# A change to a kernel

A Trainium2 kernel in raw Bass. Each change is traced through the code before it is run; then its result is given, and at the end why.

## The inputs

From the reference program:

~~~python
D_MODEL = 1024
BATCH = 1
SEQ = 512
DEPTH = 1
DEC_BATCH = 8
DEC_SEQ = 16
PAST_LEN = 1024
CHUNK = 64
CONV_W = 4
LRU_WIDTH = 1024
LRU_HEADS = 8
LRU_BLOCK = LRU_WIDTH // LRU_HEADS
LRU_C = 8.0
D_INNER = 2 * D_MODEL
SSD_HEAD_DIM = 64
SSD_HEADS = D_INNER // SSD_HEAD_DIM
SSD_GROUPS = 4
HEADS_PER_GROUP = SSD_HEADS // SSD_GROUPS
D_STATE = 128
SSD_CONV_DIM = D_INNER + 2 * SSD_GROUPS * D_STATE
N_BRANCH = 2
FFN_DIM = 2816
EPS = 1e-6
IN_COLS = 2 * LRU_WIDTH + D_INNER + SSD_CONV_DIM + SSD_HEADS + N_BRANCH * D_MODEL
kernel_name = 'hybrid_rglru_ssd_macaron_stream_step'
~~~

The reference program's inputs, by name, type and shape:

~~~text
x_prompt: float32 [1, 512, 1024]
x_sample: float32 [8, 16, 1024]
state_lru_conv: float32 [1, 8, 3, 1024]
state_lru_h: float32 [1, 8, 1024]
state_ssd_conv: float32 [1, 8, 3, 3072]
state_ssd_h: float32 [1, 8, 32, 64, 128]
norm_ffn1_g: float32 [1, 1024]
ffn1_w_up: float32 [1, 1024, 5632]
ffn1_w_down: float32 [1, 2816, 1024]
norm_mix_g: float32 [1, 1024]
w_in: float32 [1, 1024, 9248]
b_gate: float32 [1, 2048]
lru_conv_w: float32 [1, 4, 1024]
lru_conv_b: float32 [1, 1024]
lru_w_rg: float32 [1, 8, 128, 128]
lru_b_rg: float32 [1, 1024]
lru_w_ig: float32 [1, 8, 128, 128]
lru_b_ig: float32 [1, 1024]
lru_lambda: float32 [1, 1024]
ssd_conv_w: float32 [1, 4, 3072]
ssd_conv_b: float32 [1, 3072]
ssd_dt_bias: float32 [1, 32]
ssd_A_log: float32 [1, 32]
ssd_D: float32 [1, 32]
ssd_norm_g: float32 [1, 2048]
w_br_lru: float32 [1, 1024, 1024]
w_br_ssd: float32 [1, 2048, 1024]
w_out: float32 [1, 1024, 1024]
norm_ffn2_g: float32 [1, 1024]
ffn2_w_up: float32 [1, 1024, 5632]
ffn2_w_down: float32 [1, 2816, 1024]
norm_final_g: float32 [1024]
~~~

## The kernel

This version passes the check below. Parts that the changes do not touch are left out, as marked.

~~~python
from contextlib import ExitStack
import concourse.bass as bass
from concourse import mybir
F32 = mybir.dt.float32
F32R = mybir.dt.float32r
ACT = mybir.ActivationFunctionType
ALU = mybir.AluOpType
P = 128
D_MODEL = 1024
SEQ, DEC_B, DEC_L = 512, 8, 16
TOK = SEQ + DEC_B * DEC_L
HALF = TOK // 2
KT = D_MODEL // P
NT = TOK // P
FFN = 2816
FFN_GROUPS = [8, 8, 6]
HEADS, HD, NS = 32, 64, 128
GROUPS, HPG = 4, 8
PAIRS = HPG // 2
D_INNER = 2048
CONV_TILES = KT + 24
COL_GATE, COL_Z, COL_XBC, COL_DT, COL_MIX = 1024, 2048, 4096, 7168, 7200
HIST = 3
EXT_P = HIST + SEQ
EXT = EXT_P + DEC_B * (HIST + DEC_L)
TAIL = HIST * (1 + DEC_B)
# ... lines 27 to 34 left out
U_DT, O_DT = U_LRU + 2 * KT - 1, O_LRU + 2 * KT - 1
GRP_UNITS, GRP_OUTS = 18, 30
UG_Z, UG_MIX, UG_BR = 6, 10, 14
OG_Z = 6
OG_MIX = (10, 13, 20, 21)
OG_OLD, OG_NEW = (11, 14), (16, 18)
OG_BR = 22
U_GRP, O_GRP = U_DT + 2, O_DT + 2
U_MRG, O_MRG = U_GRP + GROUPS * GRP_UNITS, O_GRP + GROUPS * GRP_OUTS
O_TAIL, TAIL_OUTS = O_MRG + KT, 5
U_OUT, O_OUT = U_MRG + KT, O_TAIL + TAIL_OUTS
U_FFN2, O_FFN2 = U_OUT + KT, O_OUT + KT
# ... lines 47 to 51 left out
SQ_FFN1, SQ_MIX, SQ_GRP, SQ_FFN2 = 0, KT, 2 * KT, 2 * KT + GROUPS * SQG
XN_FFN1, XN_MIX, XN_GRP, XN_FFN2 = 0, KT, 2 * KT, 2 * KT + GROUPS * PAIRS
# ... lines 54 to 66 left out
SEMAPHORES = """const xin0 xin1 xin2 xin3 xin4 params w_in0 w_in1 w_hi_done w_lo_done out_ready out_free
# ... lines 68 to 70 left out
h0_in0 h0_in1 hs_step hs_out hp_mm hp_cp hp_out yz acc_zero gate_th gate_out gate_in0 gate_in1 mg_b mg_v yl_hi_done yl_lo_done
mh_done ml_done reload tails_out gfin fin_a fin_v y_dma""".split()
def feature_tile(buf, i):
    return buf[:, bass.ds(i, 1), :].rearrange("p o n -> p (o n)")
# ... lines 75 to 78 left out
def layer(nc, x_prompt, x_sample, state_lru_conv, state_lru_h, state_ssd_conv, state_ssd_h,
# ... lines 80 to 82 left out
          w_br_lru, w_br_ssd, w_out, norm_ffn2_g, ffn2_w_up, ffn2_w_down, norm_final_g,
          y_prompt, y_sample, lru_conv_p, lru_h_p, ssd_conv_p, ssd_h_p,
          lru_conv_s, lru_h_s, ssd_conv_s, ssd_h_s):
    ctx = ExitStack()
    with ctx:
        def sb(stack, name, shape, dt=F32):
            return stack.enter_context(nc.sbuf_tensor(name, shape, dt))
        s = {n: ctx.enter_context(nc.semaphore(n)) for n in SEMAPHORES}
        resid = sb(ctx, "resid", [P, KT, TOK])
        act_hi = sb(ctx, "act_hi", [P, KT, TOK], F32R)
        act_lo = sb(ctx, "act_lo", [P, KT, TOK], F32R)
# ... lines 94 to 104 left out
        lam_t = sb(ctx, "lam_t", [P, 8, KT])
        lru_c = sb(ctx, "lru_c", [P, KT])
        tail = sb(ctx, "tail", [P, CONV_TILES, TAIL])
        h0_lru = sb(ctx, "h0_lru", [P, KT, DEC_B])
        h_tail = sb(ctx, "h_tail", [P, KT, 1 + DEC_B])
        head_vec = sb(ctx, "head_vec", [HEADS, 4])
        eps_col = sb(ctx, "eps_col", [P, 1])
        ln_col = sb(ctx, "ln_col", [P, 1])
        squares = sb(ctx, "squares", [P, 2, TOK])
        rstd = sb(ctx, "rstd", [P, TOK])
        rtmp = sb(ctx, "rtmp", [P, TOK])
        rvar = sb(ctx, "rvar", [P, TOK])
        with ExitStack() as sc:
            x_rows = sb(sc, "x_rows", [P, NT, D_MODEL])
            hist_rows = sb(sc, "hist_rows", [DEC_B * HIST, CONV_TILES * P])
            h0_rows = sb(sc, "h0_rows", [DEC_B, D_MODEL])
            vec_rows = sb(sc, "vec_rows", [P, 2, P])
        with ExitStack() as sc:
            h_hi = sb(sc, "h_hi", [P, 8, TOK], F32R)
            h_lo = sb(sc, "h_lo", [P, 8, TOK], F32R)
            ff_t = sb(sc, "ff_t", [P, TOK])
            ff_a = sb(sc, "ff_a", [P, TOK])
            ff_h = sb(sc, "ff_h", [P, TOK])
            tail_rows = sb(sc, "tail_rows", [TAIL, CONV_TILES * P])
            htail_rows = sb(sc, "htail_rows", [1 + DEC_B, D_MODEL])
            g_fin = sb(sc, "g_fin", [P, D_MODEL])
            y_out = sb(sc, "y_out", [P, 2, D_MODEL])
            fin = sb(sc, "fin", [P, 8, NT])
        y_sq = squares[:, :, 0:512]
# ... lines 134 to 145 stand in the diff
        da_hr = sb(mix, "da_hr", [P, NT, HEADS], F32R)
        da_lo = sb(mix, "da_lo", [P, NT, HEADS])
        dd_col = sb(mix, "dd_col", [P, NT, HEADS])
        e_tot = sb(mix, "e_tot", [P, NT - 1, HEADS])
        with ExitStack() as sc:
            dt_x, dt_e, dt_w, dt_l, dt_row, da_row, keep, e_row = (
                sb(sc, n, [HEADS, TOK]) for n in
                ("dt_x", "dt_e", "dt_w", "dt_l", "dt_row", "da_row", "keep", "e_row"))
            with ExitStack() as lru:
                w_gates = sb(lru, "w_gates", [P, 2, P])
                xc, t_r, t_i, l_a, l_t2, l_a2, l_u, g_2, g_q, g_t, h_seq = (
                    sb(lru, n, [P, TOK]) for n in
                    ("xc", "t_r", "t_i", "l_a", "l_t2", "l_a2", "l_u", "g_2", "g_q", "g_t", "h_seq"))
                l_ah = sb(lru, "l_ah", [P, DEC_B])
        e_g = sb(mix, "e_g", [HPG, TOK])
# ... lines 161 to 164 left out
        with ExitStack() as sc:
            lmat = sb(sc, "lmat", [P, HPG, P])
            cbm = sb(sc, "cbm", [P, P])
            b_tok = sb(sc, "b_tok", [P, P])
            xd = sb(sc, "xd", [P, HPG, HD])
            xdd = sb(sc, "xdd", [P, HPG, HD])
            ht = sb(sc, "ht", [P, HPG, HD])
            b_seq = sb(sc, "b_seq", [P, DEC_B, NS])
            h0_t = sb(sc, "h0_t", [P, 2, DEC_B, NS])
            es = sb(sc, "es", [P, PAIRS * P])
            y_t = sb(sc, "y_t", [P, PAIRS, P])
            hp_rows = sb(sc, "hp_rows", [P, PAIRS, NS])
            h0_a = sb(sc, "h0_a", [P, 2, DEC_B, NS])
            with ExitStack() as dc:
                m_hi = sb(dc, "m_hi", [P, HPG, P], F32R)
                m_lo = sb(dc, "m_lo", [P, HPG, P], F32R)
            h0_b = sb(sc, "h0_b", [P, 2, DEC_B, NS])
        h0 = (h0_a, h0_b)
        with ExitStack() as sc:
            yn_hi = sb(sc, "yn_hi", [P, PAIRS, TOK], F32R)
            yn_lo = sb(sc, "yn_lo", [P, PAIRS, TOK], F32R)
# ... lines 186 to 190 left out
        gate_spill = nc.dram_tensor("gate_spill", [KT, P, 2 * TOK], F32, kind="Internal").ap()
        gate_buf = (rtmp[:, :], ext[:, HIST:HIST + TOK], ext[:, HIST:HIST + TOK], rtmp[:, :])
        def v(col, n=1):
            return vec[:, bass.ds(col, n)]
# ... lines 195 to 208 left out
        def _(sp):
            def load(k, base, per, i, src, nk=KT, wide=False):
                side = (base + k) % 2
                if not (isinstance(i, int) and base + per * i + k < 2):
                    sp.wait_ge(s["w_lo_done"], per * i + (base + k - 1))
                dst = w_raw[:, side, 0:nk, :]
                if wide:
                    dst = w_raw[:, side, :, :].rearrange("p (k two) c -> p k (two c)", two=2)
                sp.dma_start(dst, src).then_inc(s[f"w_in{side}"], 16)
            def cols(w, c, k0=0, nk=KT, width=P):
                return w[k0 * P:(k0 + nk) * P, bass.ds(c, width)].rearrange("(k p) c -> p k c", p=P)
            def load_ffn(u, o, ci, w_up, w_down, first):
                tile0 = 0
                for gi, n, uu, _, _, ud, _ in ffn_plan(u, o, ci):
                    start = 0
                    if first and gi == 0:
                        for k in range(2):
                            load(k, 0, 2, 0, cols(w_up, k * FFN))
                        start = 1
                    with sp.Fori(start, n) as i:
                        for k in range(2):
                            load(k, uu, 2, i, cols(w_up, i * P + (tile0 * P + k * FFN)))
                    with sp.Fori(0, KT // 2) as i:
                        for k in range(2):
                            load(k, ud, 2, i, cols(w_down, i * (2 * P) + k * P, tile0, n), n)
                    tile0 += n
            for t in range(NT):
                src = x_prompt[0, t * P:(t + 1) * P, :] if t < NT - 1 else x_sample.rearrange("b l d -> (b l) d")
                sp.dma_start(x_rows[:, t, :], src).then_inc(s[f"xin{t}"], 16)
            load_ffn(*FFNS[0], True)
            with sp.Fori(0, KT - 1) as j:
                for k in range(2):
                    load(k, U_LRU, 2, j, cols(W_IN, j * P + k * COL_GATE))
            for k, c in enumerate(((KT - 1) * P, COL_DT, (KT - 1) * P + COL_GATE)):
                load(k, U_LRU, 2, KT - 1, cols(W_IN, c))
            with sp.Fori(0, GROUPS) as g:
                for k in range(PAIRS):
                    load(k, U_GRP, GRP_UNITS, g, cols(W_IN, g * 512 + (COL_XBC + k * P)))
                for k in range(2):
                    load(4 + k, U_GRP, GRP_UNITS, g, cols(W_IN, g * P + (COL_XBC + D_INNER + k * 512)))
                for k in range(PAIRS):
                    load(UG_Z + k, U_GRP, GRP_UNITS, g, cols(W_IN, g * 512 + (COL_Z + k * P)))
                for f in range(4):
                    m, kind = divmod(f, 2)
                    load(UG_MIX + f, U_GRP, GRP_UNITS, g, cols(W_IN, g * 256 + (COL_MIX + kind * D_MODEL + m * P)))
# ... lines 254 to 267 stand in the diff
            load_ffn(*FFNS[1], False)
            for t in range(NT):
                sp.wait_ge(s["out_free"], O_FIN + t + 1)
                dst = y_prompt[0, t * P:(t + 1) * P, :] if t < NT - 1 else y_sample.rearrange("b l d -> (b l) d")
                sp.dma_start(dst, y_out[:, t % 2, :]).then_inc(s["y_dma"], 16)
                if t < NT - 1:
                    sp.wait_ge(s["y_dma"], 16 * (t + 1))
            sp.wait_ge(s["y_dma"], 16 * NT)
        @block.gpsimd
        def _(pool):
            steps = [0]
            def chain(ins):
                steps[0] += 1
                ins.then_inc(s["const"], 1)
                pool.wait_ge(s["const"], steps[0])
            chain(pool.memset(ident[:, :], 0.0))
# ... lines 284 to 306 left out
            pool.dma_start(x_spill, resid[:, :, :].rearrange("p k t -> p (k t)")).then_inc(s["spill"], 16)
# ... lines 308 to 310 left out
            def history(n, c):
                pool.wait_ge(s["conv"], n * 7 + 1)
                dst = ext[:, EXT_P:EXT].rearrange("p (b c) -> p b c", b=DEC_B)[:, :, 0:HIST]
                src = tail[:, bass.ds(c, 1), HIST:TAIL].rearrange("p o (b w) -> p (o b) w", b=DEC_B)
                pool.tensor_copy(dst, src).then_inc(s["hist_in"], 1)
            def last_rows(n, c):
                pool.wait_ge(s["ext_in"], n * 3 + 3)
                dst = tail[:, bass.ds(c, 1), :].rearrange("p o w -> p (o w)")
                pool.tensor_copy(dst[:, 0:HIST], ext[:, SEQ:EXT_P]).then_inc(s["tail_in"], 1)
                src = ext[:, EXT_P:EXT].rearrange("p (b c) -> p b c", b=DEC_B)[:, :, DEC_L:DEC_L + HIST]
                pool.tensor_copy(dst[:, HIST:TAIL].rearrange("p (b w) -> p b w", b=DEC_B), src).then_inc(s["tail_in"], 1)
                pool.wait_ge(s["tail_in"], n * 2 + 2)
            def lru_front(j):
                pool.wait_ge(s["gates_mm"], j + 1)
                pool.dma_start(w_gates[:, 0, :], lru_w_rg[0, bass.ds(j, 1)].rearrange("o i j -> i (o j)")).then_inc(s["wg_in"], 16)
                pool.dma_start(w_gates[:, 1, :], lru_w_ig[0, bass.ds(j, 1)].rearrange("o i j -> i (o j)")).then_inc(s["wg_in"], 16)
                history(j, j)
                last_rows(j, j)
            def lru_tails(j):
                pool.wait_ge(s["lru_v"], j * LV + LV_SCAN)
                dst = h_tail[:, bass.ds(j, 1), :].rearrange("p o b -> p (o b)")
# ... lines 332 to 334 left out
            with pool.Fori(0, KT - 1) as j:
# ... lines 336 to 342 left out
            with pool.Fori(0, GROUPS) as g:
                pool.wait_ge(s["out_free"], g * GRP_OUTS + O_GRP)
                pool.dma_start(e_g[:, :], e_spill[bass.ds(g * HPG, HPG), :]).then_inc(s["eg_in"], 16)
                with nc.allow_non_contiguous_dma(reason="one number per head"):
                    pool.dma_start(d_g[:, :], ssd_D[0, bass.ds(g * HPG, HPG)].rearrange("(h o) -> h o", o=1)).then_inc(s["eg_in"], 16)
                pool.memset(ht[:, :, :], 0.0).then_inc(s["ht_zero"], 1)
                def load_state(qq):
                    for a in range(2):
                        pool.dma_start(h0[qq][:, a, :, :], h_src[bass.ds(g * PAIRS + (2 * qq + a), 1)].rearrange(
# ... lines 352 to 358 left out
                for t in range(NT):
                    if t > 0:
                        pool.wait_ge(s["ssd_p"], g * SP_GRP + (SP * (t - 1) + SP_SEG))
                    le = le_mask[:, t // (NT - 1), :].unsqueeze(1).to_broadcast([P, HPG, P])
                    for part, dst in ((da_hr, m_hi), (da_lo, m_lo)):
                        col = part[:, t, bass.ds(g * HPG, HPG)]
                        if part is da_hr:
                            col = col.bitcast(F32)
                        pool.tensor_tensor(dst[:, :, :], col.unsqueeze(2).to_broadcast([P, HPG, P]), le,
                                           ALU.mult).then_inc(s["m_built"], 1)
                pool.wait_ge(s["ssd_p"], g * SP_GRP + (SP * (NT - 1) + SP_SEG))
                load_state(1)
                pool.wait_ge(s["ssd_a"], g * (SA * NT) + (SA * (NT - 1) + SA_BT))
                pool.tensor_tensor(b_seq[:, :, :], b_tok[:, :].unsqueeze(1).to_broadcast([P, DEC_B, NS]),
                                   seq_mask[:, :].unsqueeze(2).to_broadcast([P, DEC_B, NS]),
                                   ALU.mult).then_inc(s["bseq"], 1)
# ... lines 375 to 380 stand in the diff
            pool.dma_start(lru_conv_p[0, 0], tail_rows[0:HIST, 0:D_MODEL]).then_inc(s["tails_out"], 16)
            pool.dma_start(ssd_conv_p[0, 0], tail_rows[0:HIST, D_MODEL:]).then_inc(s["tails_out"], 16)
            pool.dma_start(lru_conv_s[0].rearrange("b w c -> (b w) c"), tail_rows[HIST:TAIL, 0:D_MODEL]).then_inc(s["tails_out"], 16)
            pool.dma_start(ssd_conv_s[0].rearrange("b w c -> (b w) c"), tail_rows[HIST:TAIL, D_MODEL:]).then_inc(s["tails_out"], 16)
            pool.dma_start(lru_h_p[0], htail_rows[0:1, :]).then_inc(s["tails_out"], 16)
            pool.dma_start(lru_h_s[0], htail_rows[1:1 + DEC_B, :]).then_inc(s["tails_out"], 16)
            pool.dma_start(g_fin[:, :], norm_final_g.rearrange("(o d) -> o d", o=1).to_broadcast([P, D_MODEL])).then_inc(s["gfin"], 16)
            pool.wait_ge(s["tails_out"], 96)
            pool.wait_ge(s["gfin"], 16)
        @block.tensor
        def _(pe):
            def open_out(o):
                if not (isinstance(o, int) and o < 2):
                    pe.wait_ge(s["out_free"], o - 1)
            def products(dst, side, tiles, hi, lo, ready=None):
# ... lines 396 to 404 left out
                ins.then_inc(s["out_ready"], 1)
            def unit(ub, ob, per_u, per_o, i, hi, lo, nk=KT, ready=None):
                pe.wait_ge(s["w_lo_done"], i * per_u + (ub + 1))
                open_out(i * per_o + ob)
                products(out(ob), ub % 2, [(t, t) for t in range(nk)], hi, lo, ready)
# ... lines 410 to 415 left out
            def ffn(u, o, ci, sq0, xn0):
                norm_sum(sq0 + KT)
                cut = ("xh_done", "xl_done", xn0, 0)
                for gi, n, uu, ou, cc, ud, od in ffn_plan(u, o, ci):
                    with pe.Fori(0, n) as i:
                        for k in range(2):
                            unit(uu + k, ou + k, 2, 2, i, act_hi, act_lo,
                                 ready=cut if gi == 0 and k == 0 else None)
                    hidden = ("ff_hi", "ff_lo", cc, n - 2)
                    with pe.Fori(0, KT // 2) as i:
                        for k in range(2):
                            unit(ud + k, od + k, 2, 2, i, h_hi, h_lo, n, ready=hidden if k == 0 else None)
            pe.wait_ge(s["const"], N_CONST)
            for o in range(2 * NT):
# ... lines 430 to 435 left out
                ins.then_inc(s["out_ready"], 1)
            pe.wait_ge(s["params"], 16 * N_PARAMS)
            open_out(2 * NT)
            for c in range(CONV_TILES):
                ins = pe.transpose(pu[0][:, c // 16, (c % 16) * 24:(c % 16) * 24 + 24],
                                   hist_rows[:, c * P:(c + 1) * P], ident[0:24, 0:24])
            ins.then_inc(s["out_ready"], 1)
# ... lines 443 to 448 left out
            ins.then_inc(s["out_ready"], 1)
# ... lines 450 to 459 left out
            with pe.Fori(0, KT - 1) as j:
                for k in range(2):
                    unit(U_LRU + k, O_LRU + k, 2, 2, j, act_hi, act_lo,
                         ready=("xh_done", "xl_done", XN_MIX, 0) if k == 0 else None)
                lru_gates(j)
            for k in range(3):
                unit(U_LRU + k, O_LRU + k, 2, 2, KT - 1, act_hi, act_lo)
# ... lines 467 to 483 left out
            with pe.Fori(0, GROUPS) as g:
                def grp_unit(k, nk=KT):
                    unit(U_GRP + k, O_GRP + k, GRP_UNITS, GRP_OUTS, g, act_hi, act_lo)
# ... lines 487 to 524 left out
                def gate_unit(f):
                    unit(U_GRP + UG_MIX + f, O_GRP + OG_MIX[f], GRP_UNITS, GRP_OUTS, g, act_hi, act_lo)
# ... lines 527 to 558 left out
                def old_states(qq):
                    pe.wait_ge(s[f"h0_in{qq}"], g * 32 + 32)
                    for a in range(2):
                        o = O_GRP + OG_OLD[qq] + a
                        open_out(g * GRP_OUTS + o)
                        for b in range(DEC_B):
                            ins = pe.transpose(pu[o % 2][:, b // 4, (b % 4) * P:(b % 4 + 1) * P], h0[qq][:, a, b, :], ident[:, :])
                        ins.then_inc(s["out_ready"], 1)
                def from_states(qq):
                    for a in range(2):
                        q = 2 * qq + a
                        pe.wait_ge(s["out_free"], g * GRP_OUTS + (O_GRP + OG_OLD[qq] + a + 1))
# ... lines 571 to 575 left out
                def new_states(qq):
                    for a in range(2):
                        o = O_GRP + OG_NEW[qq] + a
                        open_out(g * GRP_OUTS + o)
# ... lines 580 to 584 left out
                        ins.then_inc(s["out_ready"], 1)
# ... lines 586 to 590 left out
                old_states(1)
                pe.wait_ge(s["bseq"], g + 1)
                new_states(0)
                from_states(1).then_inc(s["ssd_p"], 1)
                new_states(1)
                gate_unit(2)
                norm_sum(g * SQG + (SQ_GRP + SQG))
                gate_unit(3)
                for r in range(4):
                    pe.wait_ge(s["w_lo_done"], g * GRP_UNITS + (U_GRP + UG_BR + r + 1))
                    for m in range(2):
                        o = O_GRP + OG_BR + 2 * r + m
                        open_out(g * GRP_OUTS + o)
                        products(out(o), (U_GRP + UG_BR + r) % 2, [(k, 2 * k + m) for k in range(PAIRS)], yn_hi, yn_lo,
                                 ready=("xh_done", "xl_done", g * PAIRS + XN_GRP, 0)
# ... lines 606 to 612 stand in the diff
                open_out(o)
                for b in range(8):
                    ins = pe.transpose(pu[o % 2][0:TAIL, b // 4, (b % 4) * P:(b % 4 + 1) * P], tail[:, 8 * a + b, :], ident[:, :])
                ins.then_inc(s["out_ready"], 1)
            o = O_TAIL + 4
            open_out(o)
            for b in range(KT):
                ins = pe.transpose(pu[o % 2][0:1 + DEC_B, b // 4, (b % 4) * P:(b % 4 + 1) * P], h_tail[:, b, :], ident[:, :])
# ... lines 621 to 627 stand in the diff
            for t in range(NT):
                o = O_FIN + t
                open_out(o)
                for k in range(KT):
                    ins = pe.transpose(pu[o % 2][:, k // 4, (k % 4) * P:(k % 4 + 1) * P], resid[:, k, t * P:(t + 1) * P], ident[:, :])
                ins.then_inc(s["out_ready"], 1)
        @block.scalar
        def _(act):
            def cut_weights(u, per, i):
                side = u % 2
                act.wait_ge(s[f"w_in{side}"], i * (8 * per) + 16 * (u // 2 + 1))
                act.activation(w_hi[:, side, :, :], w_raw[:, side, :, :], ACT.Copy).then_inc(s["w_hi_done"], 1)
            def take(u, o, per_u, per_o, i):
                act.wait_ge(s["out_ready"], i * per_o + (o + 1))
                cut_weights(u + 2, per_u, i)
# ... lines 643 to 654 left out
            def norm_cut(xn0, count, hi):
                for k in range(count):
                    act.wait_ge(s["xn_done"], xn0 + (k + 1))
                    act.activation(hi[:, k, :], squares[:, k % 2, :], ACT.Copy).then_inc(s["xh_done"], 1)
            def ffn(u, o, ci, n_norm, xn0, final):
                norm_rstd(n_norm, 1.0 / D_MODEL)
                norm_cut(xn0, KT, act_hi)
                if not final:
                    lru_decay()
                for gi, n, uu, ou, cc, ud, od in ffn_plan(u, o, ci):
                    with act.Fori(0, n) as i:
# ... lines 666 to 669 left out
                        act.activation(feature_tile(h_hi, i), ff_h[:, :], ACT.Copy).then_inc(s["ff_hi"], 1)
                    last = final and gi == len(FFN_GROUPS) - 1
                    with act.Fori(0, KT // 2 - (1 if last else 0)) as i:
                        for k in range(2):
                            take(ud + k, od + k, 2, 2, i)
                            if gi == len(FFN_GROUPS) - 1 and not final:
                                act.wait_ge(s["out_free"], i * 2 + (od + k + 1))
                                square_tile(i * 2 + (SQ_MIX + k), k, feature_tile(resid, i * 2 + k))
# ... lines 678 to 686 left out
            act.dma_start(hist_rows[:, 0:D_MODEL], state_lru_conv[0].rearrange("b w c -> (b w) c")).then_inc(s["params"], 16)
            act.dma_start(hist_rows[:, D_MODEL:], state_ssd_conv[0].rearrange("b w c -> (b w) c")).then_inc(s["params"], 16)
# ... lines 689 to 705 left out
            for k in range(KT):
                square_tile(SQ_FFN1 + k, k % 2, resid[:, k, :])
            ffn(U_FFN1, O_FFN1, 0, 0, XN_FFN1, False)
            norm_rstd(1, 1.0 / D_MODEL)
            norm_cut(XN_MIX, KT, act_hi)
            def to_ext(o, per_o, i, n):
                act.wait_ge(s["hist_in"], n + 2)
                act.activation(ext[:, HIST:HIST + HALF], pu[o % 2][:, 0, 0:HALF], ACT.Copy).then_inc(s["ext_in"], 1)
                act.activation(ext[:, HIST + HALF:EXT_P], pu[o % 2][:, 1, 0:SEQ - HALF], ACT.Copy).then_inc(s["ext_in"], 1)
                act.activation(ext[:, EXT_P:EXT].rearrange("p (b c) -> p b c", b=DEC_B)[:, :, HIST:],
                               sampled(pu[o % 2][:, 1, SEQ - HALF:HALF]), ACT.Copy).then_inc(s["ext_in"], 1)
# ... lines 717 to 719 left out
            def lru_head(j, last=False):
# ... lines 721 to 724 left out
                r = 2 if last else 1
# ... lines 726 to 740 left out
                if not last:
# ... lines 742 to 745 left out
            with act.Fori(0, KT - 1) as j:
                lru_head(j)
            take(U_DT, O_DT, 1, 1, 0)
            act.wait_ge(s["out_free"], O_DT + 1)
            act.activation(dt_e[:, :], dt_x[:, :], ACT.Abs).then_inc(s["dt_a"], 1)
            act.wait_ge(s["dt_a"], 1)
            act.activation(dt_e[:, :], dt_e[:, :], ACT.Exp, scale=-1.0).then_inc(s["dt_a"], 1)
            act.activation(head_vec[:, 2:3], head_vec[:, 1:2], ACT.Exp).then_inc(s["dt_a"], 1)
            act.wait_ge(s["dt_v"], 4)
            act.activation(dt_l[:, :], dt_w[:, :], ACT.Ln).then_inc(s["dt_a"], 1)
            act.wait_ge(s["dt_v"], 12)
            act.activation(e_row[:, :], e_row[:, :], ACT.Exp).then_inc(s["dt_a"], 1)
            act.wait_ge(s["dt_v"], 14)
            act.activation(da_hr[:, :, :], da_col[:, :, :], ACT.Copy).then_inc(s["dt_a"], 1)
            act.wait_ge(s["dt_p"], 2)
# ... lines 761 to 767 stand in the diff
                    act.wait_ge(s["out_free"], g * GRP_OUTS + (O_GRP + k))
                    act.activation(halves(rtmp[:, :]), out(O_GRP + k), ACT.Tanh, scale=0.5).then_inc(s["z_th"], 1)
                def gate(f):
                    m, kind = divmod(f, 2)
                    o = O_GRP + OG_MIX[f]
                    take(U_GRP + UG_MIX + f, o, GRP_UNITS, GRP_OUTS, g)
                    act.wait_ge(s["out_free"], g * GRP_OUTS + o)
                    if f > 0:
                        act.wait_ge(s["gate_out"], g * 64 + 16 * f)
                    act.activation(halves(gate_buf[f]), out(o), ACT.Tanh, scale=0.5,
                                   bias=v(g * 2 + (V_BG + kind * KT + m))).then_inc(s["gate_th"], 1)
                def gate_store(f):
                    m, kind = divmod(f, 2)
                    act.wait_ge(s["out_free"], g * GRP_OUTS + (O_GRP + OG_MIX[f] + 1))
                    act.dma_start(gate_spill[bass.ds(g * 2 + m, 1), :, kind * TOK:(kind + 1) * TOK].rearrange(
                        "o p t -> p (o t)"), gate_buf[f]).then_inc(s["gate_out"], 16)
                for k in range(PAIRS + 2):
                    take(U_GRP + k, O_GRP + k, GRP_UNITS, GRP_OUTS, g)
                    to_ext(O_GRP + k, GRP_OUTS, g, g * 6 + (KT + k))
# ... lines 787 to 790 left out
                for t in range(NT):
                    act.wait_ge(s["ssd_p"], g * SP_GRP + (SP * t + SP_CB))
                    act.activation(b_tok[:, :], pn[0][:, 1, 0:P], ACT.Copy).then_inc(s["ssd_a"], 1)
# ... lines 794 to 807 left out
                    act.activation(es[:, :], pn[1][:, 0, :], ACT.Copy).then_inc(s["ssd_a"], 1)
                    if t == NT - 2:
                        gate_store(0)
                        act.wait_ge(s["hp_cp"], g + 1)
                        act.dma_start(hp_dst[:, bass.ds(g * PAIRS, PAIRS), :], hp_rows[:, :, :]).then_inc(s["hp_out"], 16)
                for qq in range(2):
                    for a in range(2):
                        act.wait_ge(s["out_free"], g * GRP_OUTS + (O_GRP + OG_NEW[qq] + a + 1))
                        act.dma_start(h_dst[bass.ds(g * PAIRS + (2 * qq + a), 1)].rearrange("o r b n -> r (o b) n"),
                                      h0[qq][:, a, :, :]).then_inc(s["hs_out"], 16)
                act.wait_ge(s["yz"], g * SQG + SQG)
                square_tile(g * SQG + (SQ_GRP + PAIRS), 0, xf[:, 0:PAIRS, SEQ:TOK],
                            squares[:, 0, 0:PAIRS * P].rearrange("p (q c) -> p q c", q=PAIRS))
                gate(2)
                gate_store(2)
                norm_rstd(g + 2, 0.25 / 512)
                norm_cut(g * PAIRS + XN_GRP, PAIRS, yn_hi)
# ... lines 825 to 840 stand in the diff
                    take(U_OUT + k, O_OUT + k, 2, 2, i)
                    act.wait_ge(s["out_free"], i * 2 + (O_OUT + k + 1))
                    square_tile(i * 2 + (SQ_FFN2 + k), k, feature_tile(resid, i * 2 + k))
            ffn(U_FFN2, O_FFN2, 22, 2 + GROUPS, XN_FFN2, True)
            for t in range(NT):
                act.wait_ge(s["out_ready"], O_FIN + t + 1)
                if t:
                    act.wait_ge(s["fin_a"], 2 * t - 1)
                act.activation(y_sq, pu[(O_FIN + t) % 2][:, :, :], ACT.Square,
                               accum_out=fin[:, 0, t:t + 1]).then_inc(s["fin_a"], 1)
                act.wait_ge(s["fin_v"], 6 * t + 1)
                act.activation(fin[:, 2, t:t + 1], fin[:, 1, t:t + 1], ACT.Sqrt).then_inc(s["fin_a"], 1)
        @block.vector
        def _(dve):
            def stt(dst, a, scalar, b, op0, op1):
                return dve.scalar_tensor_tensor(out=dst, in0=a, scalar=scalar, in1=b, op0=op0, op1=op1)
            def cut_weights(u, per, i):
                side = u % 2
                dve.wait_ge(s["w_hi_done"], i * per + (u + 1))
                dve.tensor_tensor(w_lo[:, side, :, :], w_raw[:, side, :, :], w_hi[:, side, :, :].bitcast(F32),
                                  ALU.subtract).then_inc(s["w_lo_done"], 1)
            def take(u, o, per_u, per_o, i, ahead=True):
                if ahead:
                    cut_weights(u + 2, per_u, i)
                dve.wait_ge(s["out_ready"], i * per_o + (o + 1))
# ... lines 866 to 872 left out
            def norm(n, xn0, src, count, scale, gain, hi, lo):
# ... lines 874 to 883 left out
                def rest(k):
                    dve.wait_ge(s["xh_done"], xn0 + (k + 1))
                    dve.tensor_tensor(lo[:, k, :], squares[:, k % 2, :], hi[:, k, :].bitcast(F32),
                                      ALU.subtract).then_inc(s["xl_done"], 1)
# ... lines 888 to 894 left out
            def ffn(u, o, ci, n_norm, xn0, gain, final):
                norm(n_norm, xn0, resid, KT, 1.0 / D_MODEL, lambda k: gain + k, act_hi, act_lo)
                if not final:
                    lru_decay()
                for gi, n, uu, ou, cc, ud, od in ffn_plan(u, o, ci):
                    with dve.Fori(0, n) as i:
# ... lines 901 to 905 left out
                        dve.tensor_tensor(halves(ff_h[:, :]), halves(ff_a[:, :]), out(ou + 1), ALU.mult).then_inc(s["out_free"], 1)
                        dve.wait_ge(s["ff_hi"], i + (cc + 1))
                        dve.tensor_tensor(feature_tile(h_lo, i), ff_h[:, :], feature_tile(h_hi, i).bitcast(F32),
                                          ALU.subtract).then_inc(s["ff_lo"], 1)
                    last = final and gi == len(FFN_GROUPS) - 1
                    def down(i, k, ahead=True):
                        take(ud + k, od + k, 2, 2, i, ahead)
                        r = halves(feature_tile(resid, i * 2 + k))
# ... lines 914 to 918 left out
                    with dve.Fori(0, KT // 2 - (1 if last else 0)) as i:
                        for k in range(2):
                            down(i, k)
                    if last:
# ... lines 923 to 947 left out
            for o in range(2 * NT):
                dve.wait_ge(s["out_ready"], o + 1)
                dve.tensor_copy(resid[:, 4 * (o % 2):4 * (o % 2) + 4, (o // 2) * P:(o // 2 + 1) * P],
# ... lines 951 to 954 left out
            dve.wait_ge(s["out_ready"], 2 * NT + 1)
            dve.tensor_copy(tail[:, :, HIST:TAIL].rearrange("p (b c) w -> p b c w", b=2),
                            pu[0][:, :, 0:384].rearrange("p b (c w) -> p b c w", c=16)).then_inc(s["out_free"], 1)
            dve.wait_ge(s["out_ready"], 2 * NT + 2)
            chained("start_v", 0, dve.tensor_copy(vec[:, :], pu[1][:, 0, 0:240]), 1)
            dve.tensor_copy(h0_lru[:, :, :].rearrange("p k b -> p (k b)"), pu[1][:, 1, 0:KT * DEC_B]).then_inc(s["out_free"], 1)
            ffn(U_FFN1, O_FFN1, 0, 0, XN_FFN1, V_NF1, False)
            norm(1, XN_MIX, resid, KT, 1.0 / D_MODEL, lambda k: V_NMIX + k, act_hi, act_lo)
            dve.wait_ge(s["spill"], 16)
            def convolve(dst, n, per_o, i, o, w, step, bias):
                dve.wait_ge(s["ext_in"], n * 3 + 3)
                es_ = ext[:, EXT_P:EXT].rearrange("p (b c) -> p b c", b=DEC_B)
                dp, ds = dst[:, 0:SEQ], sampled(dst[:, SEQ:TOK])
                dve.tensor_scalar(dp, ext[:, 0:SEQ], v(w), v(bias), ALU.mult, ALU.add).then_inc(s["out_free"], 1)
                dve.tensor_scalar(ds, es_[:, :, 0:DEC_L], v(w), v(bias), ALU.mult, ALU.add).then_inc(s["conv"], 1)
                for k in range(1, 4):
# ... lines 971 to 976 left out
                    stt(ds, es_[:, :, k:k + DEC_L], v(w + step * k), ds, ALU.mult, ALU.add).then_inc(s["conv"], 1)
# ... lines 978 to 980 left out
            def lru_head(j, last=False):
# ... lines 982 to 987 left out
                r = 2 if last else 1
# ... lines 989 to 994 left out
                done(dve.tensor_scalar(t_r[:, :], t_r[:, :], 1.0, lru_c[:, bass.ds(j, 1)], ALU.add, ALU.mult))
# ... lines 996 to 1000 left out
                if not last:
# ... lines 1002 to 1006 left out
                done(dve.tensor_tensor(l_ah[:, :], a0, h0_lru[:, bass.ds(j, 1), :].rearrange("p o b -> p (o b)"), ALU.mult))
# ... lines 1008 to 1015 left out
                done(stt(feature_tile(resid, j), g_t[:, :], 0.5, h_seq[:, :], ALU.mult, ALU.mult))
            lru_front(0)
            with dve.Fori(0, KT - 1) as j:
                lru_head(j)
            take(U_DT, O_DT, 1, 1, 0)
            dve.tensor_scalar(halves(dt_x[:, :]), out(O_DT)[0:HEADS], head_vec[:, 0:1], None, ALU.add).then_inc(s["out_free"], 1)
            chained("dt_v", 0, dve.memset(keep[:, :], 1.0), 1)
            chained("dt_v", 0, dve.memset(keep[:, 0:SEQ:P], 0.0), 2)
            chained("dt_v", 0, dve.memset(keep[:, SEQ:TOK:DEC_L], 0.0), 3)
            dve.wait_ge(s["dt_a"], 3)
            chained("dt_v", 0, dve.tensor_scalar(dt_w[:, :], dt_e[:, :], 1.0, None, ALU.add), 4)
            chained("dt_v", 0, dve.tensor_scalar(dt_row[:, :], dt_w[:, :], -1.0, TINY, ALU.add, ALU.add), 5)
            chained("dt_v", 0, dve.reciprocal(dt_row[:, :], dt_row[:, :]), 6)
            dve.wait_ge(s["dt_a"], 4)
            chained("dt_v", 0, stt(dt_l[:, :], dt_l[:, :], TINY, dt_e[:, :], ALU.add, ALU.mult), 7)
            chained("dt_v", 0, dve.tensor_tensor(dt_l[:, :], dt_l[:, :], dt_row[:, :], ALU.mult), 8)
            chained("dt_v", 0, stt(dt_row[:, :], dt_x[:, :], 0.0, dt_l[:, :], ALU.max, ALU.add), 9)
            chained("dt_v", 0, dve.tensor_scalar(head_vec[:, 3:4], head_vec[:, 2:3], -1.0, None, ALU.mult), 10)
            chained("dt_v", 0, dve.tensor_scalar(da_row[:, :], dt_row[:, :], head_vec[:, 3:4], None, ALU.mult), 11)
            chained("dt_v", 0, dve.tensor_tensor_scan(e_row[:, :], keep[:, :], da_row[:, :], 0.0, ALU.mult, ALU.add), 12)
            dve.wait_ge(s["dt_p"], 1)
            chained("dt_v", 0, dve.tensor_copy(dt_col[:, :, :].rearrange("p t h -> p (t h)"), pn[0][:, 0, 0:NT * HEADS]), 13)
            chained("dt_v", 0, dve.tensor_copy(da_col[:, :, :].rearrange("p t h -> p (t h)"), pn[0][:, 0, NT * HEADS:2 * NT * HEADS]), 14)
            dve.wait_ge(s["dt_a"], DT_A)
# ... lines 1040 to 1046 stand in the diff
                    dve.wait_ge(s["ssd_p"], g * SP_GRP + (SP * t + step))
                def sa(t, step):
                    dve.wait_ge(s["ssd_a"], g * (SA * NT) + (SA * t + step))
                def sv(t, step):
                    dve.wait_ge(s["ssd_v"], g * SV_GRP + (SV * t + step))
                def per_head(ap):
                    return ap.unsqueeze(2).to_broadcast([P, HPG, HD])
                def silu_z(q):
                    k = UG_Z + q
                    take(U_GRP + k, O_GRP + k, GRP_UNITS, GRP_OUTS, g)
                    dve.wait_ge(s["z_th"], g * PAIRS + (q + 1))
                    stt(halves(sz[:, q, :]), halves(rtmp[:, :]), 1.0, out(O_GRP + k), ALU.add, ALU.mult).then_inc(s["out_free"], 1)
                def gate(f):
                    take(U_GRP + UG_MIX + f, O_GRP + OG_MIX[f], GRP_UNITS, GRP_OUTS, g)
                    dve.wait_ge(s["gate_th"], g * 4 + (f + 1))
                    dve.tensor_scalar(gate_buf[f], gate_buf[f], 1.0, None, ALU.add).then_inc(s["out_free"], 1)
                for k in range(PAIRS + 2):
                    take(U_GRP + k, O_GRP + k, GRP_UNITS, GRP_OUTS, g)
                    c = g * PAIRS + k if k < PAIRS else g + (16 + 4 * (k - PAIRS))
                    convolve(xf[:, k, :], g * 6 + (KT + k), GRP_OUTS, g, O_GRP + k, c + V_SCW, 24, c + V_SCB)
# ... lines 1067 to 1071 left out
                for t in range(NT):
# ... lines 1073 to 1077 left out
                    done(dve.tensor_tensor(xd[:, :, :], x_tok, per_head(dt_col[:, t, bass.ds(g * HPG, HPG)]), ALU.mult))
                    done(dve.tensor_tensor(xdd[:, :, :], x_tok, per_head(dd_col[:, t, bass.ds(g * HPG, HPG)]), ALU.mult))
# ... lines 1080 to 1086 left out
                    else:
                        def old_states(qq):
                            for a in range(2):
                                o = O_GRP + OG_OLD[qq] + a
                                dve.wait_ge(s["out_ready"], g * GRP_OUTS + (o + 1))
# ... lines 1092 to 1099 left out
                        def new_states(qq):
                            for a in range(2):
                                o = O_GRP + OG_NEW[qq] + a
                                dve.wait_ge(s["out_ready"], g * GRP_OUTS + (o + 1))
                                dve.wait_ge(s["hs_step"], g * 4 + (2 * qq + a + 1))
                                hv = h0[qq][:, a, :, :].rearrange("p (c b) n -> p c (b n)", c=2)
                                dve.tensor_tensor(hv, hv, pu[o % 2][:, :, :], ALU.add).then_inc(s["out_free"], 1)
# ... lines 1107 to 1126 left out
                    if t < NT - 1:
                        done(dve.tensor_tensor(ht[:, :, :], ht[:, :, :], per_head(e_tot[:, t, bass.ds(g * HPG, HPG)]), ALU.mult))
# ... lines 1129 to 1145 left out
                    ins = dve.tensor_tensor(sampled_sum, sampled_sum, squares[:, 0, q * P:(q + 1) * P], ALU.add)
                    if q < PAIRS - 1:
                        ins.then_inc(s["sq_part"], 1)
                        dve.wait_ge(s["sq_part"], g * (PAIRS - 1) + (q + 1))
                    else:
                        ins.then_inc(s["sq_added"], 1)
                gate(2)
                norm(g + 2, g * PAIRS + XN_GRP, xf, PAIRS, 0.25 / 512, lambda k: g * PAIRS + (V_SNG + k), yn_hi, yn_lo)
                gate(3)
                dve.wait_ge(s["acc_zero"], 1)
                for r in range(4):
                    for m in range(2):
                        o = O_GRP + OG_BR + 2 * r + m
                        if m == 1:
                            cut_weights(U_GRP + UG_BR + 2 + r, GRP_UNITS, g)
# ... lines 1161 to 1171 stand in the diff
                    dve.wait_ge(s[f"gate_in{m}"], i * 16 + 16)
                    dve.wait_ge(s["mg_v"], i * 2 + (m + 2))
                    dve.tensor_tensor(m_b[:, :], gates[:, m, TOK:], feature_tile(acc_ssd, i * 2 + m), ALU.mult).then_inc(s["mg_b"], 1)
                    take(U_MRG + m, O_MRG + m, 2, 2, i)
                    dve.tensor_tensor(halves(m_a[:, :]), halves(gates[:, m, 0:TOK]), out(O_MRG + m), ALU.mult).then_inc(s["out_free"], 1)
                    dve.wait_ge(s["out_free"], i * 2 + (O_MRG + m + 1))
# ... lines 1178 to 1185 stand in the diff
                dst, rows_ = (tail_rows[:, a * D_MODEL:(a + 1) * D_MODEL], TAIL) if a < 4 else (htail_rows[:, :], 1 + DEC_B)
                dve.tensor_copy(dst.rearrange("p (b c) -> p b c", b=2), pu[o % 2][0:rows_, :, :]).then_inc(s["out_free"], 1)
            dve.wait_ge(s["reload"], 16)
            dve.wait_ge(s["ml_done"], KT)
            clear_sum(2 + GROUPS)
            with dve.Fori(0, KT // 2) as i:
                for k in range(2):
                    take(U_OUT + k, O_OUT + k, 2, 2, i)
                    stt(halves(feature_tile(resid, i * 2 + k)), out(O_OUT + k), 0.5,
                        halves(feature_tile(x_res, i * 2 + k)), ALU.mult, ALU.add).then_inc(s["out_free"], 1)
                    add_square(i * 2 + (SQ_FFN2 + k), k)
            ffn(U_FFN2, O_FFN2, 22, 2 + GROUPS, XN_FFN2, V_NF2, True)
            dve.wait_ge(s["gfin"], 16)
            for t in range(NT):
                f = [fin[:, k, t:t + 1] for k in range(8)]
                dve.wait_ge(s["fin_a"], 2 * t + 1)
                chained("fin_v", 6 * t, dve.tensor_scalar(f[1], f[0], 1.0 / D_MODEL, EPS, ALU.mult, ALU.add), 1)
# ... lines 1203 to 1212 left out
_INS = ['x_prompt', 'x_sample', 'state_lru_conv', 'state_lru_h', 'state_ssd_conv', 'state_ssd_h',
# ... lines 1214 to 1216 left out
        'w_br_lru', 'w_br_ssd', 'w_out', 'norm_ffn2_g', 'ffn2_w_up', 'ffn2_w_down', 'norm_final_g']
_OUTS = [(1, SEQ, D_MODEL), (DEC_B, DEC_L, D_MODEL),
         (1, 1, HIST, D_MODEL), (1, 1, D_MODEL), (1, 1, HIST, 24 * P), (1, 1, HEADS, HD, NS),
         (1, DEC_B, HIST, D_MODEL), (1, DEC_B, D_MODEL), (1, DEC_B, HIST, 24 * P), (1, DEC_B, HEADS, HD, NS)]
# ... lines 1221 to 1236 left out
~~~

## The check

Each version is built for the chip and then run in the instruction-level simulator with its race detector on. The run must end, and the outputs must be finite and agree with the reference within bounds. A version can fail by a data race, a semaphore race, a deadlock, NaN or inf, wrong values, a read of memory that it has not written, or a refusal by the build. The simulator fills memory that was never written with NaN and refuses most reads of bytes that still belong to an earlier tile. The race detector takes semaphore waits and drains, with what follows from them, as order. Queue order serves between TensorE's matmuls and transposes, except in the row-tile case below; on another engine it does not order a compute instruction's write after an earlier compute instruction's read, whatever the distance. It also counts as data races, when nothing orders them, two engines on one PSUM bank and 32-partition quadrant, reads included; two matmuls from different row tiles of one tiling mode into one bank and quadrant; and two Pool instructions in which different Q7 cores both read or both write the same 16 partitions, the cores being counted from each operand's start partition. A wait on an engine's compute instruction covers its earlier compute instructions. Most reads of SBUF or PSUM bytes last written under another tensor's name are refused, padding included.

## Change 1, to the kernel above

~~~diff
--- before.py
+++ after.py
@@ -134,12 +134,11 @@
         mix = ExitStack()
         acc_ssd = sb(mix, "acc_ssd", [P, KT, TOK])
         with ExitStack() as mrg:
-            yl_hi = sb(mrg, "yl_hi", [P, KT, TOK], F32R)
-            yl_lo = sb(mrg, "yl_lo", [P, KT, TOK], F32R)
+            mh_hi = sb(mrg, "mh_hi", [P, KT, TOK], F32R)
+            mh_lo = sb(mrg, "mh_lo", [P, KT, TOK], F32R)
             gates = sb(mrg, "gates", [P, 2, 2 * TOK])
             m_a, m_b = (sb(mrg, n, [P, TOK]) for n in ("m_a", "m_b"))
-        with ExitStack() as ob:
-            x_res = sb(ob, "x_res", [P, KT, TOK])
+            x_res = sb(mrg, "x_res", [P, KT, TOK])
         ext = sb(mix, "ext", [P, EXT])
         dt_col = sb(mix, "dt_col", [P, NT, HEADS])
         da_col = sb(mix, "da_col", [P, NT, HEADS])
@@ -254,14 +253,9 @@
                 for r in range(4):
                     src = w_br_ssd[0][bass.ds(g * 512, 512), 256 * r:256 * (r + 1)].rearrange("(k p) c -> p k c", p=P)
                     load(UG_BR + r, U_GRP, GRP_UNITS, g, src, wide=True)
-            sp.wait_ge(s["gate_out"], GROUPS * 64)
-            with sp.Fori(1, KT // 2 + 1) as i1:
+            with sp.Fori(0, KT // 2) as i:
                 for m in range(2):
-                    load(m, U_MRG - 2, 2, i1, cols(w_br_lru[0], i1 * 256 + (m * P - 256)))
-                for m in range(2):
-                    sp.wait_ge(s["mg_v"], i1 * 2 + (m - 1))
-                    sp.dma_start(gates[:, m, :], gate_spill[bass.ds(i1 * 2 + (m - 2), 1)].rearrange(
-                        "o p t -> p (o t)")).then_inc(s[f"gate_in{m}"], 16)
+                    load(m, U_MRG, 2, i, cols(w_br_lru[0], i * 256 + m * P))
             with sp.Fori(0, KT // 2) as i:
                 for k in range(2):
                     load(k, U_OUT, 2, i, cols(w_out[0], i * 256 + k * P))
@@ -375,6 +369,12 @@
                 pool.wait_ge(s["hs_out"], g * 64 + 64)
                 pool.wait_ge(s["hp_out"], g * 16 + 16)
                 pool.wait_ge(s["gate_out"], g * 64 + 48)
+            pool.wait_ge(s["gate_out"], GROUPS * 64)
+            pool.wait_ge(s["out_free"], O_MRG)
+            for c in range(KT):
+                if c >= 2:
+                    pool.wait_ge(s["mg_v"], c + 1)
+                pool.dma_start(gates[:, c % 2, :], gate_spill[c]).then_inc(s[f"gate_in{c % 2}"], 16)
             pool.wait_ge(s["out_free"], O_TAIL)
             pool.dma_start(x_res[:, :, :].rearrange("p k t -> p (k t)"), x_spill).then_inc(s["reload"], 16)
             pool.wait_ge(s["out_free"], O_TAIL + TAIL_OUTS)
@@ -606,7 +606,7 @@
                                  if r == 0 and m == 0 else None)
             with pe.Fori(0, KT // 2) as i:
                 for m in range(2):
-                    unit(U_MRG + m, O_MRG + m, 2, 2, i, yl_hi, yl_lo,
+                    unit(U_MRG + m, O_MRG + m, 2, 2, i, act_hi, act_lo,
                          ready=("yl_hi_done", "yl_lo_done", 0, 0) if m == 0 else None)
             for a in range(4):
                 o = O_TAIL + a
@@ -621,7 +621,7 @@
             ins.then_inc(s["out_ready"], 1)
             with pe.Fori(0, KT // 2) as i:
                 for k in range(2):
-                    unit(U_OUT + k, O_OUT + k, 2, 2, i, act_hi, act_lo,
+                    unit(U_OUT + k, O_OUT + k, 2, 2, i, mh_hi, mh_lo,
                          ready=("mh_done", "ml_done", 0, 0) if k == 0 else None)
             ffn(U_FFN2, O_FFN2, 22, SQ_FFN2, XN_FFN2)
             pe.wait_ge(s["out_free"], O_FIN)
@@ -761,7 +761,7 @@
             act.activation(dd_col[:, :, :].rearrange("p t h -> p (t h)"), pn[1][:, 0, 0:NT * HEADS], ACT.Exp).then_inc(s["dt_a"], 1)
             act.activation(e_tot[:, :, :].rearrange("p t h -> p (t h)"), pn[1][:, 1, 0:(NT - 1) * HEADS], ACT.Exp).then_inc(s["dt_a"], 1)
             lru_head(KT - 1, True)
-            with act.Fori(0, GROUPS) as g:
+            def group(g, last):
                 def silu_z(q):
                     k = UG_Z + q
                     take(U_GRP + k, O_GRP + k, GRP_UNITS, GRP_OUTS, g)
@@ -825,16 +825,21 @@
                 gate(3)
                 gate_store(3)
                 for r in range(4):
+                    if last:
+                        if r == 0:
+                            act.wait_ge(s["out_ready"], O_GRP + g * GRP_OUTS + OG_MIX[3] + 1)
+                        for k in range(2 * r, 2 * r + 2):
+                            act.activation(act_hi[:, k, :], resid[:, k, :], ACT.Copy).then_inc(s["yl_hi_done"], 1)
                     take(U_GRP + UG_BR + r, O_GRP + OG_BR + 2 * r + 1, GRP_UNITS, GRP_OUTS, g)
                 act.wait_ge(s["gate_out"], g * 64 + 64)
-            act.wait_ge(s["out_free"], O_MRG)
-            for k in range(KT):
-                act.activation(yl_hi[:, k, :], resid[:, k, :], ACT.Copy).then_inc(s["yl_hi_done"], 1)
+            with act.Fori(0, GROUPS - 1) as g:
+                group(g, False)
+            group(GROUPS - 1, True)
             with act.Fori(0, KT // 2) as i:
                 for m in range(2):
                     take(U_MRG + m, O_MRG + m, 2, 2, i)
                     act.wait_ge(s["mg_v"], i * 2 + (m + 3))
-                    act.activation(feature_tile(act_hi, i * 2 + m), feature_tile(resid, i * 2 + m),
+                    act.activation(feature_tile(mh_hi, i * 2 + m), feature_tile(resid, i * 2 + m),
                                    ACT.Copy).then_inc(s["mh_done"], 1)
             with act.Fori(0, KT // 2) as i:
                 for k in range(2):
@@ -1040,7 +1045,7 @@
             chained("dt_v", 0, dve.tensor_tensor(da_lo[:, :, :], da_col[:, :, :], da_hr[:, :, :].bitcast(F32), ALU.subtract), 15)
             chained("dt_v", 0, dve.tensor_tensor(dd_col[:, :, :], dd_col[:, :, :], dt_col[:, :, :], ALU.mult), 16)
             lru_head(KT - 1, True)
-            with dve.Fori(0, GROUPS) as g:
+            def group(g, last):
                 def done(ins):
                     ins.then_inc(s["ssd_v"], 1)
                 def sp_(t, step):
@@ -1161,11 +1166,16 @@
                         dve.wait_ge(s["out_ready"], g * GRP_OUTS + (o + 1))
                         acc = halves(acc_ssd[:, 2 * r + m, :])
                         dve.tensor_tensor(acc, acc, out(o), ALU.add).then_inc(s["out_free"], 1)
+                    if last:
+                        for k in range(2 * r, 2 * r + 2):
+                            dve.wait_ge(s["yl_hi_done"], k + 1)
+                            dve.tensor_tensor(act_lo[:, k, :], resid[:, k, :], act_hi[:, k, :].bitcast(F32),
+                                              ALU.subtract).then_inc(s["yl_lo_done"], 1)
+            with dve.Fori(0, GROUPS - 1) as g:
+                group(g, False)
+            group(GROUPS - 1, True)
             for k in range(2):
                 dve.memset(m_a[:, k:k + 1], 0.0).then_inc(s["mg_v"], 1)
-            for k in range(KT):
-                dve.wait_ge(s["yl_hi_done"], k + 1)
-                dve.tensor_tensor(yl_lo[:, k, :], resid[:, k, :], yl_hi[:, k, :].bitcast(F32), ALU.subtract).then_inc(s["yl_lo_done"], 1)
             dve.wait_ge(s["yl_lo_done"], KT)
             with dve.Fori(0, KT // 2) as i:
                 for m in range(2):
@@ -1178,8 +1188,8 @@
                     dve.wait_ge(s["mg_b"], i * 2 + (m + 1))
                     dve.tensor_tensor(feature_tile(resid, i * 2 + m), m_a[:, :], m_b[:, :], ALU.add).then_inc(s["mg_v"], 1)
                     dve.wait_ge(s["mh_done"], i * 2 + (m + 1))
-                    dve.tensor_tensor(feature_tile(act_lo, i * 2 + m), feature_tile(resid, i * 2 + m),
-                                      feature_tile(act_hi, i * 2 + m).bitcast(F32), ALU.subtract).then_inc(s["ml_done"], 1)
+                    dve.tensor_tensor(feature_tile(mh_lo, i * 2 + m), feature_tile(resid, i * 2 + m),
+                                      feature_tile(mh_hi, i * 2 + m).bitcast(F32), ALU.subtract).then_inc(s["ml_done"], 1)
             for a in range(5):
                 o = O_TAIL + a
                 dve.wait_ge(s["out_ready"], o + 1)
~~~

### Trace

1. Hunks in order.
 - Allocation: `yl_hi`/`yl_lo` go. `mh_hi`/`mh_lo` [P, 8, 640] F32R take their places in `mrg`, and `x_res` moves from its own stack to the end of `mrg`.
 - SP: the merge loop now only loads `w_br_lru`. Its waits on `gate_out` and `mg_v` and the `gates` DMAs are removed.
 - Pool: waits on `gate_out` and `out_free` O_MRG, then eight `gates` DMAs with `mg_v` waits.
 - PE: merge units read `act_hi, act_lo`; out units read `mh_hi, mh_lo`.
 - ACT: the group body becomes `group(g, last)`. The last group cuts `resid` into `act_hi` with `yl_hi_done`, and the merge writes `mh_hi`.
 - DVE: same split. `act_lo` is written in the last group's branch loop, and `mh_lo` in the merge.

2. Loads on SP. The old form at i1 = 1 was `load(m, U_MRG - 2, 2, i1, ...)`, which waits `w_lo_done` for 2 + U_MRG - 2 + m - 1. The new form at i = 0 waits U_MRG + m - 1. The side is (U_MRG + m) % 2 in both. The columns i*256 + m*128 equal the old ones. Nothing changes here.

3. Gate reload on Pool: can a slot be overwritten while it is read? Two memsets bring `mg_v` to 2, and merge c brings it to c + 3. Slot c % 2 was last used by merge c - 2, which ends at `mg_v` = c + 1, exactly `pool.wait_ge(s["mg_v"], c + 1)`. For c = 2 that is 3 and for c = 7 it is 8. DVE waits `gate_in{m}` at i*16 + 16, and each semaphore has only one increment outstanding, since the next DMA of that slot waits for the merge that waited for it. For c = 0 and 1, `out_free` >= O_MRG covers every earlier PE output and DVE work, and `gate_out` at 256 covers the stores to DRAM. The order holds.

4. Does cutting into `act_hi` come too early? The last reader of `act_hi` as input is `gate_unit(3)`, output O_GRP + 90 + 21. ACT waits `out_ready` for `O_GRP + g * GRP_OUTS + OG_MIX[3] + 1` with g = 3, that is, until that product has finished. The branch products read `yn_hi`/`yn_lo`. DVE writes `act_lo[:, k]` after `yl_hi_done` k + 1, which ACT gave after the same wait. PE's merge waits through `ready=("yl_hi_done", "yl_lo_done", 0, 0)`. Closed.

5. Could the last group deadlock? For r = 0, ACT does tiles 0 and 1 and then `take`, which waits for output 2r + 1. DVE takes outputs 0 and 1 and then waits for `yl_hi_done` 1 and 2, already given without depending on DVE's step. For r = 3 the tiles are 6 and 7, in the same pattern. DVE's `cut_weights` precedes its wait for output 2r + 1, and ACT's weight cut for that r follows output 2r + 1 on ACT as before. At m == 1 DVE waits `w_hi_done` of unit u + 2, which ACT gives after its `out_ready` wait; PE needs nothing from DVE beyond the slot of two outputs ago for output 2r + 1. No cycle appears.

6. The Python-integer call `group(GROUPS - 1, True)` feeds `bass.ds` and waits with constants. The `g * ...` expressions are valid with an integer.

7. Addresses next, since names moved. `mix` begins where the earlier scratch stacks begin, because every `with ExitStack() as sc` before it is closed and `y_sq` allocates nothing. Call that base B. In the FFN stack, per partition: `h_hi` 0..20480, `h_lo` ..40960, `ff_t`, `ff_a`, `ff_h` 2560 each up to 48640, `tail_rows` 32 * 128 * 4 = 16384 so 48640..65024, `htail_rows` ..69120, `g_fin` ..73216, `y_out` ..81408.
 In `mix`: `acc_ssd` 0..20480, then `mh_hi` 20480..40960, `mh_lo` 40960..61440, `gates` 61440..71680, `m_a` ..74240, `m_b` ..76800, `x_res` 76800..97280.

8. Do `mh_lo` and `tail_rows` overlap while both are live? They share B+48640..61440. 48640 - 40960 = 7680 is three tiles of 2560, so tiles 3 to 7 of `mh_lo` lie under `tail_rows`, on partitions 0 to 26 (TAIL = 27). Before the change that range held `yl_lo`, finished with once the merge products were done; the out projection read `act_lo`, which is outside B.

9. Order of the accesses. DVE writes `feature_tile(mh_lo, i * 2 + m)` through the merge loop, i = 0..3. Next on DVE comes `for a in range(5)`, whose `dve.tensor_copy(dst..., pu[o % 2][0:rows_, :, :])` for a = 0..3 writes `tail_rows[:, a * D_MODEL:...]`, 4096 bytes each. a = 0 covers 48640..52736 (tile 3 and part of 4), and a = 3 covers 60928..65024. Only after that does the out projection run: PE's `unit(U_OUT + k, O_OUT + k, 2, 2, i, mh_hi, mh_lo, ...)` waits in `open_out` for `out_free` O_OUT - 1 = O_TAIL + 4, so all four `tail_rows` copies are complete. The first out unit takes all tiles t = 0..7 and both cuts, so it must read `mh_lo[:, 3, :]` on partitions 0 to 26.

10. Is this a race or a stale read? The tail copies follow the `mh_lo` writes on DVE, with waits between; PE's read follows the copies through `out_free`. Everything is ordered, and no reader of `mh_lo` precedes the copies. So the read finds bytes last written under the name `tail_rows`, which the check refuses. It would otherwise give wrong low-order parts, with conv tail rows in place of residuals.

11. The other overlays. `mh_hi` lies under `h_lo`, written only in the second FFN after the out products. `x_res` at 76800 meets `y_out`, written at the end. `gates` meets `tail_rows`, `htail_rows` and `g_fin` as it did before, after the merge. `mh_hi` over the group's buffers is written only after `mg_v` 3, reached after DVE took output O_MRG, so PE is past the group.

12. Space: visible tensors below B come to roughly 105 KB, plus 97280, against about 208 KiB usable on trn2 according to the Trainium skill's SBUF page. The lines left out prevent an exact sum, but the margin looks like several KiB.

13. Weighing: the merge should run through. The first out unit then meets the overwritten `mh_lo` tiles on every schedule. The forecast is a refused read of another tensor's bytes, with wrong values only if that rule did not apply.

Verdict before the run: it reads memory that it has not written, or goes out of bounds (chance of passing: 4 in 100).

### Result

The version read memory that it had not written, or went out of bounds.

~~~text
RuntimeError: Attempt to read data for sbuf tensor mh_lo (id: 48) accessed memory that's potentially conflicting with
  - tail_rows (line 89, 
~~~

## Trying a fix

Step 10 of the trace found this: the message names `mh_lo` (id 48) as read and `tail_rows` as the conflict, the bytes B+48640..61440 of step 8; its text is cut after "line 89, ". Tail rows and `g_fin` need homes outside both the `mh` cuts and the second FFN's buffers.

~~~diff
--- before.py
+++ after.py
@@ -126,18 +126,21 @@
             ff_a = sb(sc, "ff_a", [P, TOK])
             ff_h = sb(sc, "ff_h", [P, TOK])
-            tail_rows = sb(sc, "tail_rows", [TAIL, CONV_TILES * P])
-            htail_rows = sb(sc, "htail_rows", [1 + DEC_B, D_MODEL])
-            g_fin = sb(sc, "g_fin", [P, D_MODEL])
             y_out = sb(sc, "y_out", [P, 2, D_MODEL])
             fin = sb(sc, "fin", [P, 8, NT])
         y_sq = squares[:, :, 0:512]
         mix = ExitStack()
+        with ExitStack() as ob:
+            x_res = sb(ob, "x_res", [P, KT, TOK])
         acc_ssd = sb(mix, "acc_ssd", [P, KT, TOK])
         with ExitStack() as mrg:
             mh_hi = sb(mrg, "mh_hi", [P, KT, TOK], F32R)
             mh_lo = sb(mrg, "mh_lo", [P, KT, TOK], F32R)
-            gates = sb(mrg, "gates", [P, 2, 2 * TOK])
-            m_a, m_b = (sb(mrg, n, [P, TOK]) for n in ("m_a", "m_b"))
-            x_res = sb(mrg, "x_res", [P, KT, TOK])
+            with ExitStack() as sc:
+                gates = sb(sc, "gates", [P, 2, 2 * TOK])
+                m_a, m_b = (sb(sc, n, [P, TOK]) for n in ("m_a", "m_b"))
+            with ExitStack() as sc:
+                tail_rows = sb(sc, "tail_rows", [TAIL, CONV_TILES * P])
+                htail_rows = sb(sc, "htail_rows", [1 + DEC_B, D_MODEL])
+                g_fin = sb(sc, "g_fin", [P, D_MODEL])
         ext = sb(mix, "ext", [P, EXT])
         dt_col = sb(mix, "dt_col", [P, NT, HEADS])
~~~

`tail_rows`, `htail_rows` and `g_fin` now take B+61440..86016, above `mh_lo` and above the FFN stack, which ends at 56992. They follow `gates`, dead after the merge. `x_res` lies over `acc_ssd`; its reload waits for `out_free` O_TAIL, after the last `acc_ssd` read. The peak here falls from 97280 to 86016. The remaining risk is an ordering gap at the new overlays, or a fault later in the run that the refusal hid. Chance of passing: 86 in 100.

The patched version passed the check.

The run confirms that the new layout removes the conflict and that its orders and space hold in the simulator; it was not run on a chip. The patch cures the fault and adds no wait. It gives up `x_res` at the end of `mrg`: over `acc_ssd`, its reload cannot move ahead of the merge's last `acc_ssd` read, though it already waits for `out_free` O_TAIL. No run tested the two moves separately.

## Why change 1 failed

The deciding rule comes from the check: most reads of bytes last written under another tensor's name are refused, and order between the accesses does not lift it. In the kernel before, the low cuts under the tail copies were used up by the merge products ahead of those copies, while the out projection read `act_lo`, outside the overlay. By the code, a chip would also read tail rows as low-order residuals (not run).

The trace in hindsight. Steps 8 and 9 decided it and hold. Step 3 is loose in "covers every earlier PE output and DVE work": DVE's `act_lo` subtractions for k = 6 and 7 are issued after the `out_free` increment of the last branch output, so O_MRG does not cover them; they touch no `gates` bytes. Step 12's "visible tensors below B come to roughly 105 KB" takes in tensors seen only by their use, such as `w_raw`: the printed allocations there sum to 78552 bytes, and the rest lies in left-out lines. The failing run reached a read, so the build found space for change 1; the patched version passed too. Step 11's "written only in the second FFN" leaves out that the first FFN also writes `h_lo`, before `mh_hi` is in use. Its clause that `gates` meets the tail tensors only after the merge also holds for the patched version, where `tail_rows` starts at the same byte as `gates`.

To carry over. When a change moves a tensor in overlaid stacks, or makes one live longer at an address, list every tensor of the other stacks on those bytes. Check that none is written on them between a write of the moved tensor there and the last read of what that write left.
